# A change to a kernel

A Trainium2 kernel in raw Bass. Each change is traced through the code before it is run; then its result is given, and at the end why.

## The inputs

From the reference program:

~~~python
D_MODEL = 1024
BATCH = 1
SEQ = 1024
DEPTH = 2
DEC_BATCH = 8
DEC_SEQ = 4
PAST_LEN = 1024
PAGE_SIZE = 128
N_SELF = DEPTH // 2
MLSTM_HEADS = 8
MLSTM_DK = D_MODEL // 16
MLSTM_DV = D_MODEL // 8
MLSTM_CHUNK = 128
SB_HEADS = 16
SB_HEAD_DIM = D_MODEL // SB_HEADS
SB_BLOCK = 128
SB_BIAS_INIT = -6.0
D_FF = 4 * D_MODEL
EPS = 1e-6
kernel_name = 'yoco_mlstm_stickbreak_step'
_drawn_inputs = setup_inputs
def setup_inputs(seed: int = 0) -> dict:
    key = jax.random.key(seed)
    ks = jax.random.split(key, 24)
    f32 = jnp.float32
    n_pages = PAST_LEN // PAGE_SIZE
    n_used = DEC_BATCH * n_pages
    n_phys = n_used + (n_used + 3) // 4
    n_cross = DEPTH - N_SELF
    in_a = 2 * MLSTM_HEADS * MLSTM_DK + 2 * MLSTM_HEADS * MLSTM_DV + 2 * MLSTM_HEADS
    sbw = SB_HEADS * SB_HEAD_DIM
    def nrm(k, shape, scale=1.0):
        return jax.random.normal(k, shape, f32) * scale
    def gain(k, shape):
        return 1.0 + 0.02 * jax.random.normal(k, shape, f32)
    page_table = jax.random.permutation(ks[7], n_phys)[:n_used].reshape(DEC_BATCH, n_pages).astype(jnp.int32)
    return {
        'x_prompt': nrm(ks[0], (BATCH, SEQ, D_MODEL)),
        'x_sample': nrm(ks[1], (DEC_BATCH, DEC_SEQ, D_MODEL)),
        'state_c': nrm(ks[2], (N_SELF, DEC_BATCH, MLSTM_HEADS, MLSTM_DK, MLSTM_DV), 0.1),
        'state_n': nrm(ks[3], (N_SELF, DEC_BATCH, MLSTM_HEADS, MLSTM_DK), 0.1),
        'state_m': nrm(ks[4], (N_SELF, DEC_BATCH, MLSTM_HEADS)),
        'cache_k': nrm(ks[5], (n_phys, PAGE_SIZE, SB_HEADS, SB_HEAD_DIM)),
        'cache_v': nrm(ks[6], (n_phys, PAGE_SIZE, SB_HEADS, SB_HEAD_DIM)),
        'page_table': page_table,
        'norm_mix': gain(ks[8], (DEPTH, D_MODEL)),
        'norm_mlp': gain(ks[9], (DEPTH, D_MODEL)),
        'w_in_a': nrm(ks[10], (N_SELF, D_MODEL, in_a), D_MODEL ** -0.5),
        'b_i': nrm(ks[11], (N_SELF, MLSTM_HEADS), 0.1),
        'b_f': 3.0 + 3.0 * jax.random.uniform(ks[12], (N_SELF, MLSTM_HEADS), f32),
        'head_norm_a': gain(ks[13], (N_SELF, MLSTM_HEADS, MLSTM_DV)),
        'w_out_a': nrm(ks[14], (N_SELF, MLSTM_HEADS * MLSTM_DV, D_MODEL), (MLSTM_HEADS * MLSTM_DV) ** -0.5),
        'norm_kv': gain(ks[15], (D_MODEL,)),
        'w_kv': nrm(ks[16], (D_MODEL, 2 * sbw), D_MODEL ** -0.5),
        'w_q_b': nrm(ks[17], (n_cross, D_MODEL, sbw), D_MODEL ** -0.5),
        'w_out_b': nrm(ks[18], (n_cross, sbw, D_MODEL), sbw ** -0.5),
        'sb_bias': SB_BIAS_INIT + 0.5 * jax.random.normal(ks[22], (n_cross, SB_HEADS), f32),
        'w_up': nrm(ks[19], (DEPTH, D_MODEL, D_FF), D_MODEL ** -0.5),
        'w_down': nrm(ks[20], (DEPTH, D_FF, D_MODEL), D_FF ** -0.5),
        'norm_final': gain(ks[21], (D_MODEL,)),
    }
def setup_inputs(seed=0):
    import zlib
    import numpy as np
    out = dict(_drawn_inputs(seed))
    spreads = {}
    factors = {'head_norm_a': 5.031,
     'norm_kv': 8.189,
     'norm_final': 7.521,
     'cache_k': 3.092,
     'norm_mlp': 3.968}
    for name, (base, spread) in spreads.items():
        noise = np.random.default_rng([zlib.crc32(name.encode()), seed]).standard_normal(out[name].shape)
        drawn = base * np.exp(spread * noise) if base else spread * noise
        out[name] = __import__('jax').numpy.asarray(drawn.astype(out[name].dtype))
    for name, factor in factors.items():
        out[name] = (out[name] * factor).astype(out[name].dtype)
    return out
~~~

## The kernel

This version passes the check below. Parts that the changes do not touch are left out, as marked.

~~~python
from contextlib import ExitStack
import concourse.bass as bass
from concourse import mybir
ALU = mybir.AluOpType
ACT = mybir.ActivationFunctionType
AX = mybir.AxisListType
F32 = mybir.dt.float32
F32R = mybir.dt.float32r
BF16 = mybir.dt.bfloat16
I32 = mybir.dt.int32
P = 128
D = 1024
# ... lines 13 to 25 left out
PAGE, NPG = 128, 8
# ... lines 27 to 44 left out
class Pipe:
# ... lines 46 to 53 left out
    def leave(self, trips):
        assert self.n - self.start == self.per, (self.n - self.start, self.per)
# ... lines 56 to 62 left out
def weight_turns(eng, stages, panel):
    n = tiles = before = 0
    for turns, panels in stages:
        per, per_tiles = len(panels), sum(x[1] for x in panels)
        assert per % 2 == 0 or (turns == 1 and panels is stages[-1][1])
# ... lines 68 to 74 left out
        before = panels[-1][1]
        if turns > 1:
            with eng.Fori(1, turns) as i:
                turn(i, before)
        n, tiles = n + per * turns, tiles + per_tiles * turns
# ... lines 80 to 106 left out
    def panel(i, n, in_slot, slot, tiles, src, gain=None):
# ... lines 108 to 116 left out
    for slot, (ap, _) in enumerate(head.panels):
# ... lines 118 to 121 left out
    for slot, (_, gain) in enumerate(head.panels):
# ... lines 123 to 136 left out
def dense_panel(pe, m, w, n, slot, before, x_ready=None):
# ... lines 138 to 143 left out
def dense_first(pe, m, w, n, slot, before, x, between=None, at=KT // 2, bank0=0):
# ... lines 145 to 148 left out
    for k in range(KT):
        if k == at and between is not None:
# ... lines 151 to 994 left out
                if x == 0 and p:
                    dve.wait_ge(num_in, 3 * p)
                    dve.wait_ge(state_out, 64 * p)
                for i, cb in enumerate(range(*TRIO_P[x])):
                    add = m.bank[7][:, i * DA:(i + 1) * DA]
                    if cb == 0:
                        dve.tensor_copy(C[:, 1, :], add).then_inc(c_ready, 1)
                    else:
                        dve.wait_ge(c_ready, NC * p + cb)
                        dve.scalar_tensor_tensor(out=C[:, cb + 1, :], in0=C[:, cb, :], scalar=decb[:, p, cb:cb + 1],
                                                 in1=add, op0=ALU.mult, op1=ALU.add).then_inc(c_ready, 1)
            def add_states_sample(p, x):
                dve.wait_ge(dcs_ready, 3 * p + x + 1)
                if x == 0:
                    dve.wait_ge(num_in, 3 * p + 3)
                for i, b in enumerate(range(*TRIO_S[x])):
                    last = dve.scalar_tensor_tensor(out=Cs[p % 2][:, b, :], in0=Cs[p % 2][:, b, :], scalar=decb[:, p, NC + b:NC + b + 1],
                                                    in1=m.bank[2][:, i * DA:(i + 1) * DA], op0=ALU.mult, op1=ALU.add)
                last.then_inc(cs_ready, 1)
            def sums(p):
                dve.wait_ge(num_out, 3 * p + 3)
                step(dve.scalar_tensor_tensor(out=den[:, :, :], in0=num[:, :, :, DV], scalar=-1.0, in1=num[:, :, :, DV],
                                              op0=ALU.mult, op1=ALU.max))
                step(dve.tensor_tensor(den[:, :, :], den[:, :, :], tokg[:, :, 64 + 2 * p:64 + 2 * p + 2].rearrange("p c h -> p h c"), ALU.max))
                step(dve.reciprocal(den[:, :, :], den[:, :, :]))
                step(dve.tensor_tensor(den2[:, :, :], den[:, :, :], den[:, :, :], ALU.mult))
                for h2 in range(2):
                    dve.wait_ge(sq_ready, 4 * p + 2 * h2 + 2)
                    dve.tensor_reduce(ss[:, h2, 0:NC], m.sq[h2][:, 0:SEQ].rearrange("p (c e) -> p c e", e=DV), AX.X, ALU.add)
                    step(dve.tensor_reduce(ss[0:NS, h2, NC:NB], sqs[:, h2:h2 + 1, :], AX.X, ALU.add))
                dve.tensor_tensor(ss[:, :, :], ss[:, :, :], den2[:, :, :], ALU.mult).then_inc(ss_ready, 1)
            def scale_heads(p):
                dve.wait_ge(r_ready, 2 * p + 2)
                step(dve.tensor_tensor(den[:, :, :], den[:, :, :], ss[:, :, :], ALU.mult))
                for h2 in range(2):
                    hv = num[:, h2, :, 0:DV]
                    dve.tensor_tensor(hv, hv, den[:, h2, :].unsqueeze(2).broadcast_to([P, NB, DV]), ALU.mult).then_inc(hn_ready, 1)
            def gate_out(x):
                _, p, (h2, g) = x
                b0, nb = GROUPS[g]
                dve.wait_ge(turned, TURN_NO[x] + 1)
                dve.wait_ge(o_ready, 2 * p + h2 + 1)
                t0, n = (b0 * P, nb * P) if b0 < NC else (SEQ, NS)
                gate = m.h[:, 2 * p + h2, t0:t0 + n]
                dve.scalar_tensor_tensor(out=gate, in0=m.bank[5 + TURN_NO[x] % 2][:, 0:n], scalar=ghead[:, 2 * p + h2:2 * p + h2 + 1],
                                         in1=gate, op0=ALU.mult, op1=ALU.mult).then_inc(turn_read_dve, 1)
            for p in range(HP + 1):
                if p:
                    sums(p - 1)
                if p == HP:
                    scale_heads(p - 1)
                for i, (x, fill) in enumerate(PLANS[p]):
                    if x[0] == "wsp":
                        weigh_queries(p, x[2])
                    elif x[0] == "scores":
                        if x[2] == 0:
                            weigh_keys(p)
                        weigh_scores(p, x[2])
                    elif x[0] == "dc":
                        add_states(p, x[2])
                    elif x[0] == "dcs":
                        add_states_sample(p, x[2])
                    elif x[0] == "out":
                        gate_out(x)
                    for t, part in fill:
                        if part == len(THIRDS) - 1:
                            read_out(tau_of(p, t))
                    if i == 4 and 0 < p < HP:
                        scale_heads(p - 1)
def mixer_b(nc, m, own):
    PAIRS = HB // 2
    GROUPS = [(0, 4), (4, 4), (8, 1)]
    SLOTS, RING = NC, 8
    PB, PAGES = 8, 2
    HALF = NPG // 2
    TILE_AT = [7, 6, 5, 4, 3, 2, 1, 0]
    CHUNKS = [[(512, (t + 1) * P), (0, 512)] if t >= 4 else [(0, (t + 1) * P)] for t in TILE_AT]
    CHUNK0 = [sum(len(x) for x in CHUNKS[:n]) for n in range(SLOTS + 1)]
    PACKS = [[(c, min(2, t + 1 - 2 * c)) for c in range(t // 2, -1, -1)] for t in TILE_AT]
    PACK0 = [sum(len(x) for x in PACKS[:n]) for n in range(SLOTS + 1)]
# ... lines 1075 to 1081 stand in the diff
    TILES = 3 * NT
    assert sum(THIRDS_AT) == TILES * len(THIRDS)
    EARLY, LAST = -2, SLOTS * PAIRS + 1
    def at(table, s, default=None):
        out = []
        for back in (-1, 0, 1):
            p, n = s // SLOTS - back, s % SLOTS + back * SLOTS
            if 0 <= p < PAIRS and n in table:
                out.append((p, table[n]))
        return out
    def turns_of(s):
        p, n = divmod(s, SLOTS)
        rows = [(kind, q, y) for q, kind in at(ROWS_AT, s) for y in range(3)]
        rows += [("new", q, g) for q, g in at(NEW_AT, s)]
        pages = [("page", p, (g, half, j)) for p, (g, half) in at(KEYS_AT, s) for j in range(SG)]
        last = s - PACK_AFTER
        packs = []
        if 0 <= last < SLOTS * PAIRS:
            p, n = divmod(last, SLOTS)
            packs = [("pack", p, (n, c)) for c in range(len(PACKS[n]))]
        sat = [("sat", p, (g, x)) for p, g in at(SAT_AT, s) for x in range(3)]
        out = []
        for i in range(max(len(pages), len(packs))):
            out += pages[i:i + 1] + packs[i:i + 1]
        return rows + out + sat + [("ys", p, g) for p, g in at(YS_AT, s)]
    TURNS = [x for s in range(EARLY, LAST) for x in turns_of(s)]
    TURN_NO = {x: i for i, x in enumerate(TURNS)}
    with ExitStack() as c:
        sb = own.tensor
        q, k = [sb(f"q{i}", [P, T]) for i in range(2)], [sb(f"k{i}", [P, T]) for i in range(2)]
        vst = sb("v_next", [P, T])
        krow, vrow = sb("k_rows", [P, NB, P]), [sb(f"v_rows{i}", [P, NB, P]) for i in range(2)]
        a = [sb(f"weights{i}", [P, 512]) for i in range(RING)]
        aT = [sb(f"weights_t{i}", [P, 512]) for i in range(2)]
        sticks = [m.sq[i] for i in range(2)]
        a_s, omb_s = sb("weights_sample", [P, T]), m.acc
        asT = sb("weights_sample_t", [P, NB, P])
        pages = [sb(f"pages{i}", [P, PAGES, P]) for i in range(PB)]
        kpT = [sb(f"page_keys_t{i}", [P, 512]) for i in range(SG)]
        qd = sb("q_sample", [P, SB, ROWS])
        ys = sb("y_sample_rows", [P, P])
        bias, nbias = sb("bias", [P, HB]), sb("minus_bias", [P, HB])
        sbias, nsbias = sb("bias_sample", [P, PAIRS]), sb("minus_bias_sample", [P, PAIRS])
        w, s = m.heads[2].w, m.heads[2].s
        spilled = m.heads[2].spilled
        landed, filled, chain = own.sem("b_landed"), own.sem("fills"), own.sem("dve_step")
        turned, turn_read = own.sem("turned"), own.sem("turn_read")
        stored_v, stored_k = own.sem("v_rows_stored"), own.sem("k_rows_stored")
        z_ready, gates_ready, scanned, a_ready = own.sem("z_ready"), own.sem("gates_ready"), own.sem("scanned"), own.sem("weights_ready")
        pv_ready, y_ok = own.sem("pv_ready"), own.sem("y_tile")
        page_in, v_used = [own.sem(f"pages_in{i}") for i in range(PB)], own.sem("value_pages_used")
        qd_ready, zs_done, gates_s = own.sem("q_sample_ready"), own.sem("zs_by_seq"), own.sem("gates_s_ready")
        scanned_s, as_ready = own.sem("scanned_s"), own.sem("weights_s_ready")
        pvs_done, ys_read, ys_ok = own.sem("pvs_by_seq"), own.sem("ys_rows_ready"), own.sem("ys_tile")
        wq_v = m.d["w_q_b"][0].rearrange("(k p) (m j) -> m p k j", p=P, j=P)
        wkv_v = m.d["w_kv"].rearrange("(k p) (m j) -> m p k j", p=P, j=P)
        panels = []
        for pp in range(PAIRS):
            panels += [(lambda i, pp=pp: wq_v[pp], NT, m.g_mix[1]),
                       (lambda i, pp=pp: wkv_v[pp], NT, m.g_kv),
                       (lambda i, pp=pp: wkv_v[pp + 8], NT, m.g_kv)]
        kp_d, vp_d = (x[0].rearrange("(c p) (q h) e -> q p c (h e)", p=P, h=2) for x in (m.d["k_prompt"], m.d["v_prompt"]))
        ks_d, vs_d = (x.rearrange("b t (q h) e -> q (b t) (h e)", h=2) for x in (m.d["k_sample"], m.d["v_sample"]))
        ck_d, cv_d = (x.rearrange("(b g) s (q h) e -> q b s g (h e)", b=2 * SB, h=2) for x in (m.k_pages, m.v_pages))
        block = c.enter_context(nc.Block())
        def hr(h2):
            return slice(h2 * DH, (h2 + 1) * DH)
        def quad(j):
            return slice(j * ROWS, (j + 1) * ROWS)
        QUARTERS = NPG // PAGES
        LOADS = 2 * SB * QUARTERS
        def load_of(l):
            p, x = divmod(l, LOADS)
            g, x = divmod(x, LOADS // 2)
            kind, x = divmod(x, LOADS // 4)
            if kind == 0:
                half, x = divmod(x, 2 * SG)
                j, part = divmod(x, 2)
                return p, "keys", g, 2 * half + part, j
            quarter, j = divmod(x, SG)
            return p, "values", g, quarter, j
# ... lines 1163 to 1173 left out
        def _(eng):
# ... lines 1175 to 1186 left out
            def load_page(l):
                p, kind, g, quarter, j = load_of(l)
                if l >= PB:
# ... lines 1190 to 1192 left out
                    else:
                        eng.wait_ge(v_used, (pu * 2 + gu) * QUARTERS + qu + 1)
# ... lines 1195 to 1202 left out
            for slot in range(EARLY, LAST):
                for p, n in at(WEIGHTS_AT, slot):
                    if 3 * p + n < len(panels):
                        weights(3 * p + n)
                used = len(at(KEYS_AT, slot)) * 2 * SG + len(at(VALUES_AT, slot)) * SG * QUARTERS
# ... lines 1208 to 1211 left out
                for p, kind in at(STORES_AT, slot):
                    rows, prompt, sample, stored = (vrow[p % 2], vp_d, vs_d, stored_v) if kind == "values" else (krow, kp_d, ks_d, stored_k)
# ... lines 1214 to 1233 left out
        def _(pe):
# ... lines 1235 to 1265 left out
            def turn(x):
# ... lines 1267 to 1271 left out
                if kind in ("values", "keys"):
                    b0, nb = GROUPS[e]
                    if kind == "values" and e == 0:
                        pe.wait_ge(w.tile_free[0], (p + 1) * TILES)
                    src = vst if kind == "values" else k[p % 2]
# ... lines 1277 to 1285 left out
                            col = (part * PAGES + i) * P
                            last = pe.transpose(bank[:, col:col + P], pages[l % PB][:, i, :], m.ident[:, :])
                elif kind == "new":
                    pe.wait_ge(w.tile_free[0], p * TILES + 2 * NT)
                    pe.wait_ge(qd_ready, p * 2 + 2)
                    for j in range(SG):
                        pe.matmul(bank[quad(j), 0:NS], qd[:, SG * e + j, :], k[p % 2][:, SEQ:T], start=True, stop=False,
                                  skip_group_check=True)
                    last = pe.matmul(bank[:, 0:NS], m.identb[:, :], m.new_mask[:, e, :], start=False, stop=True,
                                     skip_group_check=True)
                elif kind == "pack":
                    n, y = e
                    c, blocks = PACKS[n][y]
                    if y == 0 or c == 1:
                        pe.wait_ge(a_ready, unit_no(p, n, 1 if len(CHUNKS[n]) > 1 and c < 2 else 0, 1) + 1)
                    for i in range(blocks):
                        for h2 in range(2):
                            col = (2 * i + h2) * P
                            last = pe.transpose(bank[:, col:col + P], a_block(p, n, 2 * c + i, h2), m.ident[:, :])
                elif kind == "sat":
                    g, part = e
                    if part == 0:
                        pe.wait_ge(as_ready, 2 * (p * 2 + g + 1))
                    if part < 2:
                        for i in range(4):
                            last = pe.transpose(bank[:, i * P:(i + 1) * P], a_s[:, (4 * part + i) * P:(4 * part + i + 1) * P],
                                                m.ident[:, :])
                    else:
                        last = pe.transpose(bank[0:NS, 0:P], a_s[:, SEQ:T], m.ident[:, :])
                else:
                    pe.wait_ge(ys_read, p * 2 + e + 1)
                    last = pe.transpose(bank[:, 0:P], ys[:, :], m.ident[:, :])
                last.then_inc(turned, 1)
            def follow(y):
                kind, p, e = y
                if kind == "page" and e[2] == SG - 1:
                    g, half, _ = e
                    pe.wait_ge(turn_read, TURN_NO[y] + 1)
                    if half == 0:
                        pe.wait_ge(qd_ready, p * 2 + 2)
                        pe.wait_ge(w.tile_free[0], NT)
                        if p or g:
                            pe.wait_ge(ys_read, p * 2 + g)
                    else:
                        pe.wait_ge(gates_s, p * 4 + g * 2 + 1)
                    for j in range(SG):
                        last = pe.matmul(m.bank[2][quad(j), :], qd[:, SG * g + j, :], kpT[j][:, :], start=True, stop=True,
                                         skip_group_check=True)
                    last.then_inc(zs_done, 1)
                elif kind == "pack":
                    n, x = e
                    c, blocks = PACKS[n][x]
                    no = p * PACK0[SLOTS] + PACK0[n] + x
                    pe.wait_ge(turn_read, TURN_NO[y] + 1)
                    if x == 0 and (p or n):
                        pe.wait_ge(y_ok, p * SLOTS + n)
                    for i in range(blocks):
                        kb = 2 * c + i
                        for h2 in range(2):
                            col = (2 * i + h2) * P
                            last = pe.matmul(m.bank[7][hr(h2), 0:P], vrow[p % 2][:, kb, hr(h2)], aT[no % 2][:, col:col + P],
                                             start=(x == 0 and i == 0), stop=(c == 0 and i == blocks - 1), skip_group_check=True)
                    last.then_inc(pv_ready, 1)
            def values(p, g, quarter):
                if quarter == 0:
                    pe.wait_ge(turn_read, TURN_NO["sat", p, (g, 2)] + 1)
                    pe.wait_ge(gates_s, p * 4 + g * 2 + 2)
                for j in range(SG):
                    l = load_no(p, "values", g, quarter, j)
                    pe.wait_ge(page_in[l % PB], 16 * (l // PB + 1))
                for i in range(PAGES):
                    for j in range(SG):
                        l = load_no(p, "values", g, quarter, j)
                        last = pe.matmul(m.bank[2][quad(j), 0:P], asT[:, quarter * PAGES + i, quad(j)], pages[l % PB][:, i, :],
                                         start=(quarter == 0 and i == 0), stop=False, skip_group_check=True)
                last.then_inc(v_used, 1)
                if quarter == QUARTERS - 1:
                    for j in range(SG):
                        last = pe.matmul(m.bank[2][quad(j), 0:P], asT[0:NS, NC, quad(j)], vrow[p % 2][0:NS, NC, :], start=False,
                                         stop=True, skip_group_check=True)
# ... lines 1366 to 1372 stand in the diff
                    z(p, n, 0)
                before = None
                for i, y in enumerate(turns_of(slot)):
                    turn(y)
                    if fill:
                        third(p, d)
                        d, fill = d + 1, fill - 1
                    if i == 1 and lower:
                        z(p, n, 1)
                    if before is not None:
                        follow(before)
                    before = y
# ... lines 1385 to 1390 stand in the diff
                if before is not None:
# ... lines 1392 to 1397 stand in the diff
            for e in range(NT, TILES):
                pe.wait_ge(w.split, e // NT + 1)
                if e >= NT + 2:
                    pe.wait_ge(w.tile_free[0], e - 1)
                slot = (e // NT) % 2
                dense_tile(pe, m.whi[slot], m.wlo[slot], KT, 0, m.xhi, m.xlo, e % NT, m.bank[e % 2])\
                    .then_inc(w.tile_ready, 1)
                if e == 2 * NT - 1:
                    turns(EARLY, 0, 0)
            turns(EARLY + 1, 0, 0)
            for slot in range(LAST):
                p, n = divmod(slot, SLOTS)
                turns(slot, THIRDS_AT[n] if p < PAIRS - 1 else 0, sum(THIRDS_AT[:n]))
        @block.scalar
        def _(act):
            def gates(p, n, x, h2):
                c0, c1 = CHUNKS[n][x]
                act.wait_ge(z_ready, p * CHUNK0[SLOTS] + CHUNK0[n] + x + 1)
                u, head = unit_no(p, n, x, h2), 2 * p + h2
                if u >= RING:
                    pu, nu, xu, _ = UNITS[u - RING]
                    upper = len(CHUNKS[nu]) > 1 and xu == 0
                    act.wait_ge(turned, TURN_NO["pack", pu, (nu, len(PACKS[nu]) - (3 if upper else 1))] + 1)
                if x == 0 and u >= 2:
                    act.wait_ge(a_ready, u - 1)
                zb, skip = m.bank[3 + h2], int(c0 == 0)
                act.activation(a[u % RING][:, 0:c1 - c0], zb[:, 0:c1 - c0], ACT.Sigmoid, bias=bias[:, head:head + 1])
                act.activation(sticks[h2][:, c0 + skip - 1:c1 - 1], zb[:, skip:c1 - c0], ACT.Sigmoid,
                               bias=nbias[:, head:head + 1], scale=-1.0).then_inc(gates_ready, 1)
            def gates_sample(p, g, x):
                act.wait_ge(zs_done, p * 4 + g * 2 + x + 1)
                cols = slice(512 * (1 - x), 512 * (1 - x) + 512)
                act.activation(a_s[:, cols], m.bank[2][:, :], ACT.Sigmoid, bias=sbias[:, p:p + 1])
                act.activation(omb_s[:, cols], m.bank[2][:, :], ACT.Sigmoid, bias=nsbias[:, p:p + 1], scale=-1.0).then_inc(gates_s, 1)
            def read_turn(y):
                kind, p, e = y
                act.wait_ge(turned, TURN_NO[y] + 1)
                bank = m.bank[5 + TURN_NO[y] % 2]
                if kind in ("values", "keys"):
                    b0, nb = GROUPS[e]
                    n = P if e < 2 else NS
                    if kind == "values":
                        if e == 0 and p >= 2:
                            act.wait_ge(pv_ready, (p - 1) * PACK0[SLOTS])
                            act.wait_ge(pvs_done, (p - 1) * 2)
                            act.wait_ge(stored_v, 32 * (p - 1))
                        dst = vrow[p % 2]
                    else:
                        if e == 0 and p:
                            act.wait_ge(stored_k, 32 * p)
                        dst = krow
                    src = bank[0:n, :].rearrange("p (j e) -> p j e", e=P)[:, 0:nb, :]
                    act.copy(dst[0:n, b0:b0 + nb, :], src).then_inc(turn_read, 1)
                elif kind == "page":
                    g, half, j = e
                    if j == 0 and (p or g or half):
                        act.wait_ge(zs_done, p * 4 + g * 2 + half)
                    act.copy(kpT[j][:, :], bank[:, :]).then_inc(turn_read, 1)
                elif kind == "new":
                    if p or e:
                        pu, gu = (p, 0) if e else (p - 1, 1)
                        act.wait_ge(turned, TURN_NO["sat", pu, (gu, 2)] + 1)
                        act.wait_ge(as_ready, 2 * (p * 2 + e))
                    act.activation(a_s[:, SEQ:T], bank[:, 0:NS], ACT.Sigmoid, bias=sbias[:, p:p + 1])
                    act.activation(omb_s[:, SEQ:T], bank[:, 0:NS], ACT.Sigmoid, bias=nsbias[:, p:p + 1], scale=-1.0)\
                        .then_inc(turn_read, 1)
                elif kind == "pack":
                    n, c = e
                    no, width = p * PACK0[SLOTS] + PACK0[n] + c, PACKS[n][c][1] * 2 * P
                    if no >= 2:
                        act.wait_ge(pv_ready, no - 1)
                    act.copy(aT[no % 2][:, 0:width], bank[:, 0:width]).then_inc(turn_read, 1)
                elif kind == "sat":
                    g, part = e
                    if part == 0 and (p or g):
                        act.wait_ge(pvs_done, p * 2 + g)
                    if part < 2:
                        act.copy(asT[:, 4 * part:4 * part + 4, :], bank[:, :].rearrange("p (j e) -> p j e", e=P))\
                            .then_inc(turn_read, 1)
                    else:
                        act.copy(asT[0:NS, NC, :], bank[0:NS, 0:P]).then_inc(turn_read, 1)
                else:
                    for h2 in range(2):
                        dst = m.h[hr(h2), p, SEQ + SG * ST * e:SEQ + SG * ST * (e + 1)].rearrange("p (j t) -> p j t", t=ST)
                        src = bank[hr(h2), 0:P].rearrange("p (j r) -> p j r", j=SG)[:, :, 0:2 * ST]
                        ins = act.copy(dst, src.rearrange("p j (t h) -> p j t h", h=2)[:, :, :, h2])
                    ins.then_inc(turn_read, 1)
            def rows_sample(p, g):
                act.wait_ge(pvs_done, p * 2 + g + 1)
                if p or g:
                    pu, gu = (p, 0) if g else (p - 1, 1)
                    act.wait_ge(turned, TURN_NO["ys", pu, gu] + 1)
                act.copy(ys[:, :], m.bank[2][:, 0:P]).then_inc(ys_read, 1)
            for slot in range(EARLY, LAST):
                p, n = divmod(slot, SLOTS)
                turns = turns_of(slot)
                tiles = 0 <= p < PAIRS
                lower = tiles and len(CHUNKS[n]) > 1
                due = [(x, h2) for x in range(len(CHUNKS[n])) for h2 in range(2)] if tiles else []
                if due:
                    gates(p, n, *due.pop(0))
                for i, y in enumerate(turns):
# ... lines 1500 to 1505 stand in the diff
                    act.wait_ge(landed, 48)
                    act.wait_ge(chain, 2)
                if turns and turns[-1][0] == "page" and turns[-1][2][2] == SG - 1:
# ... lines 1509 to 1516 stand in the diff
            dve.wait_ge(s.rs, 1)
            def read_out(tau, bank):
                p, e = divmod(tau, TILES)
                j, t = divmod(e, NT)
                ts = slice(t * TW, (t + 1) * TW)
                dve.wait_ge(w.tile_ready, tau + 1)
                if j == 0:
                    ins = dve.scalar_tensor_tensor(out=q[p % 2][:, ts], in0=bank[:, 0:TW], scalar=DH ** -0.5,
                                                   in1=m.rs[:, ts], op0=ALU.mult, op1=ALU.mult)
                else:
                    if j == 2 and t == 0 and p:
                        dve.wait_ge(turned, TURN_NO["values", p - 1, 2] + 1)
                    ins = dve.tensor_tensor(k[p % 2][:, ts] if j == 1 else vst[:, ts], bank[:, 0:TW], m.rs[:, ts], ALU.mult)
                ins.then_inc(w.tile_free[0], 1)
            def sample_queries(p):
                dve.wait_ge(w.tile_free[0], p * TILES + NT)
                if p:
                    dve.wait_ge(zs_done, p * 4)
                    dve.wait_ge(turned, TURN_NO["new", p - 1, 1] + 1)
                for h2 in range(2):
                    dst = qd[hr(h2), :, 0:2 * ST].rearrange("p b (t h) -> p b t h", h=2)[:, :, :, h2]
                    dve.tensor_copy(dst, q[p % 2][hr(h2), SEQ:T].rearrange("p (b t) -> p b t", t=ST)).then_inc(qd_ready, 1)
            def chain_of(p, n, x):
                c0, c1 = CHUNKS[n][x]
                u = unit_no(p, n, x, 0)
                lo, hi = max(c0 - 1, 0), c1 - 1
                for h2 in range(2):
                    stick = sticks[h2][:, lo:hi][:, ::-1]
                    dve.wait_ge(gates_ready, u + h2 + 1)
                    dve.tensor_tensor_scan(stick, stick, m.zero[:, 0:1].broadcast_to([P, hi - lo]),
                                           sticks[h2][:, hi:hi + 1] if x else 1.0, ALU.mult, ALU.add).then_inc(scanned, 1)
                top = c1 if x else c1 - 1
                for h2 in range(2):
                    dve.wait_ge(scanned, u + h2 + 1)
                    at_ = a[(u + h2) % RING][:, 0:top - c0]
                    dve.tensor_tensor(at_, at_, sticks[h2][:, c0:top], ALU.mult).then_inc(a_ready, 1)
            def chain_sample(p, g, part):
                c0, c1 = ((512, T), (0, 512))[part]
                one_less = omb_s[:, c0:c1][:, ::-1]
                dve.wait_ge(gates_s, p * 4 + g * 2 + part + 1)
                if part == 0:
                    dve.wait_ge(turn_read, TURN_NO["new", p, g] + 1)
                dve.tensor_tensor_scan(one_less, one_less, m.zero[:, 0:1].broadcast_to([P, c1 - c0]),
                                       omb_s[:, c1:c1 + 1] if part else 1.0, ALU.mult, ALU.add).then_inc(scanned_s, 1)
                dve.wait_ge(scanned_s, 2 * (p * 2 + g) + part + 1)
                top = c1 if part else T - 1
                dve.tensor_tensor(a_s[:, c0:top], a_s[:, c0:top], omb_s[:, c0 + 1:top + 1], ALU.mult).then_inc(as_ready, 1)
            def run_out(p, n):
                tile = TILE_AT[n]
                dve.wait_ge(pv_ready, p * PACK0[SLOTS] + PACK0[n + 1])
                dve.tensor_copy(m.h[:, p, tile * P:(tile + 1) * P], m.bank[7][:, 0:P]).then_inc(y_ok, 1)
            for tau in range(TILES):
                read_out(tau, m.bank[5 + tau if tau < NT else tau % 2])
                if tau == NT - 1:
                    dve.wait_ge(filled, 1)
                    sample_queries(0)
                if tau == NT + 1:
                    dve.wait_ge(landed, 48)
                    dve.tensor_scalar(nbias[:, :], bias[:, :], -1.0, None, ALU.mult).then_inc(chain, 1)
                    dve.tensor_scalar(nsbias[:, :], sbias[:, :], -1.0, None, ALU.mult).then_inc(chain, 1)
            chain_sample(0, 0, 0)
            for slot in range(LAST + 1):
                p, n = divmod(slot, SLOTS)
                last = slot - PACK_AFTER - 1
                if 0 <= last < SLOTS * PAIRS:
                    run_out(*divmod(last, SLOTS))
                for pc, g in at(SUMS_AT, slot):
                    chain_sample(pc, g, 1)
                done = []
                if p < PAIRS - 1:
                    d = sum(THIRDS_AT[:n])
                    done = [(p + 1) * TILES + x // len(THIRDS) for x in range(d, d + THIRDS_AT[n]) if x % len(THIRDS) == len(THIRDS) - 1]
                if p < PAIRS:
                    chain_of(p, n, 0)
                for tau in done[0:1]:
                    read_out(tau, m.bank[tau % 2])
                if p < PAIRS and len(CHUNKS[n]) > 1:
                    chain_of(p, n, 1)
                for tau in done[1:]:
                    read_out(tau, m.bank[tau % 2])
                for pc, g in at(LATER_AT, slot):
                    chain_sample(pc, g, 0)
                for pq, _ in at(QUERIES_AT, slot):
                    if pq:
                        sample_queries(pq)
def out_and_mlp(nc, m, own, w_out, w_up, w_down, gain, gather, head, after, norm_after):
    with ExitStack() as c:
# ... lines 1604 to 1646 left out
        def _(pe):
# ... lines 1648 to 1683 left out
            if norm_after:
# ... lines 1685 to 1688 left out
                dense_first(pe, m, after.w, 0, 0, 0, after.s.x, between=sums, at=KT - 2, bank0=5)
# ... lines 1690 to 1862 left out
~~~

## The check

Each version is built for the chip and then run in the instruction-level simulator with its race detector on. The run must end, and the outputs must be finite and agree with the reference within bounds. A version can fail by a data race, a semaphore race, a deadlock, NaN or inf, wrong values, a read of memory that it has not written, or a refusal by the build. The simulator fills memory that was never written with NaN and refuses most reads of bytes that still belong to an earlier tile.

## Change 1, to the kernel above

~~~diff
--- before.py
+++ after.py
@@ -1075,7 +1075,8 @@
     PACK_AFTER, ROWS_AT = 1, {0: "values", 5: "keys"}
     KEYS_AT, NEW_AT = {-2: (0, 0), -1: (0, 1), 2: (1, 0), 3: (1, 1)}, {-2: 0, 2: 1}
     QUERIES_AT, LATER_AT, SUMS_AT, SAT_AT, VALUES_AT, YS_AT = {-3: 0}, {-1: 0, 3: 1}, {0: 0, 4: 1}, {0: 0, 4: 1}, {1: 0, 5: 1}, {2: 0, 6: 1}
-    VALUES_AFTER = {0: [0], 1: [1], 3: [2]}
+    VALUES_AFTER = {0: [0, 1], 3: [2]}
+    LAST_VALUES_AT, LAST_AFTER = {2: 0, 6: 1}, 1
     WEIGHTS_AT, STORES_AT = {0: 4, 1: 5, 4: 6}, {2: "values", 6: "keys"}
     THIRDS_AT = [4, 2, 2, 2, 4, 4, 4, 5]
     THIRDS = [(0, 3), (3, 6), (6, 8)]
@@ -1366,7 +1367,7 @@
                     last.then_inc(pvs_done, 1)
             def turns(slot, fill, d):
                 p, n = divmod(slot, SLOTS)
-                quarters = [(q, g, x) for q, g in at(VALUES_AT, slot) for x in range(QUARTERS)]
+                quarters = [(q, g, x) for q, g in at(VALUES_AT, slot) for x in range(QUARTERS - 1)]
                 tiles = 0 <= p < PAIRS
                 lower = tiles and len(CHUNKS[n]) > 1
                 if tiles:
@@ -1385,6 +1386,9 @@
                     for x in VALUES_AFTER.get(i, ()):
                         if x < len(quarters):
                             values(*quarters[x])
+                    if i == LAST_AFTER:
+                        for q, g in at(LAST_VALUES_AT, slot):
+                            values(q, g, QUARTERS - 1)
                 while fill:
                     third(p, d)
                     d, fill = d + 1, fill - 1
@@ -1392,6 +1396,7 @@
                     follow(before)
                 if len(turns_of(slot)) < 2 and lower:
                     z(p, n, 1)
+                assert len(turns_of(slot)) > LAST_AFTER or not at(LAST_VALUES_AT, slot)
                 placed = sum(len(x) for i, x in VALUES_AFTER.items() if i < len(turns_of(slot)))
                 for y in quarters[placed:]:
                     values(*y)
@@ -1500,6 +1505,9 @@
                     read_turn(y)
                     if due and (due[0][0] == 0 or i):
                         gates(p, n, *due.pop(0))
+                    if i == LAST_AFTER + 1 - (turns[LAST_AFTER + 1:][:1] in [[("ys", q, g)] for q, g in at(LAST_VALUES_AT, slot)]):
+                        for q, g in at(LAST_VALUES_AT, slot):
+                            rows_sample(q, g)
                     if i and turns[i - 1][0] == "page" and turns[i - 1][2][2] == SG - 1:
                         gates_sample(turns[i - 1][1], *turns[i - 1][2][:2])
                 if slot == EARLY:
@@ -1509,8 +1517,6 @@
                     gates_sample(turns[-1][1], *turns[-1][2][:2])
                 for x, h2 in due:
                     gates(p, n, x, h2)
-                for q, g in at(VALUES_AT, slot):
-                    rows_sample(q, g)
         @block.vector
         def _(dve):
             dve.wait_ge(spilled, 16 * KT)
~~~

### Trace

1. The diff, hunk by hunk.
 - Constants: `VALUES_AFTER` becomes `{0: [0, 1], 3: [2]}`. New names are `LAST_VALUES_AT = {2: 0, 6: 1}` and `LAST_AFTER = 1`.
 - PE `quarters`: `range(QUARTERS - 1)`, so slots 1 and 5 issue quarters 0 to 2 of the sample value product (bank 2, `asT`, `pages`, `v_used`).
 - PE loop: at `i == 1` of slots 2 and 6, `values(q, g, 3)` runs (bank 2, `pvs_done`).
 - PE: an assert that such a slot has more than one turn.
 - ACT loop: `rows_sample` runs at i = 2, or at i = 1 when turn 2 is the `ys` turn (bank 2, `ys`, `ys_read`).
 - ACT slot end: the old `rows_sample` at `VALUES_AT` slots is removed.

2. Coverage of the quarters. `NPG // PAGES` = 4 quarters. `VALUES_AT = {1: 0, 5: 1}`, so `quarters` has three entries there.
 - Slot 1 turns are the packs of tile 7: c = 3, 2, 1, 0, which is 4. After i = 0 come quarters 0 and 1; after i = 3 comes quarter 2. `placed` = 3 and nothing remains.
 - Slot 5 has 3 key rows and 2 packs of tile 3, so 5 turns and the same placement.
 - Quarter 3 follows at slots 2 and 6, and `pvs_done` still rises once per (p, g), in the same order.

 For slot −2, `at(LAST_VALUES_AT, -2)` gives p = 0 with n = −2, which is not in the table. Slot 64 gives p = 7 with n = 8, also absent. All 16 groups are served once.

3. Turn lists where the new code acts.
 - Slot 2 of any pair: `new(p,1)`, page 0, pack 0, page 1, pack 1, page 2, pack 2, page 3, pack 3, `ys(p,0)`: 10 turns.
 - Slot 6 of p < 7: `new(p+1,0)`, page 0, pack 0, page 1, pack 1, page 2, page 3, `ys(p,1)`.
 - Slot 62 (p = 7): no next pair, so pack 0, pack 1, `ys(7,1)`.

 The assert holds, the shortest list being 3. In slot 62 `turns[2:][:1]` is `[("ys", 7, 1)]`, equal to the list built from `at`, so the index is 2 − 1 = 1. Elsewhere turn 2 is a pack and the index is 2. Each index is reached.

4. Is there a cycle between PE and ACT in slot 2? PE runs turn 0, turn 1, `z(p, n, 1)`, a `follow(new)` that does nothing, then `values(p, 0, 3)`, then turn 2. ACT reads turn 0, then turn 1, with gates between, then turn 2, then waits `pvs_done >= p * 2 + 1`. That increment precedes PE's turn 2, so ACT's wait asks only for work already ahead of the turn it has just read.
 The lower `z` presumably needs the upper gates to have left banks 3 and 4; its body is left out. ACT issues those gates at slot start and after i = 0. The gate after i = 1 needs that `z`, which PE issues before `values`. No cycle on the printed lines.

5. Slot 62: PE runs turn(pack 0), turn(pack 1), and `follow(pack 0)`, which waits `turn_read` from ACT's i = 0. Then comes `values(7, 1, 3)`. ACT reads pack 1 and runs `rows_sample(7, 1)`; `ys_read` reaches 16. PE turn 2 is `ys`, waiting `7 * 2 + 1 + 1` = 16. Had the index stayed 2, ACT would have waited for that turn first; the conditional index prevents it.

6. Could the page ring lock up? Loads for pair 0: keys g 0 are 0–15, values g 0 are 16–31 (quarter 3 is 28–31), keys g 1 start at 32. `PB` = 8. Load 32 reuses the slot of 24, so 32–35 wait for quarter 2, done in slot 1. Loads 36–39 wait for quarter 3.
 Page turn j reads 32+2j and 33+2j. Page 0, before quarter 3 on PE, needs 32 and 33 only; page 2 is the first to need 36 and comes at i = 5. Loads 28–31 wait for quarter 1 (20–23), also done.
 Group 1 repeats this: page 0 of the next pair needs 64 and 65, which wait for 56 and 57, in quarter 2. Had the split left quarter 2 behind as well, page 0 would have blocked; it does not.

7. Does the loading engine, held longer at 36–39, withhold something PE needs first? The refill lines 1208–1211 are left out, so its lookahead cannot be read exactly. By the printed order weights are issued before a slot's page loads. Slots 1 and 5 thus place weights 3p+5 and 3p+6 (slot 4) ahead of the hold. The stores of slots 2 and 6 come after it, but ACT waits for `stored_v` and `stored_k` only at rows turns of later pairs. Nothing printed between quarter 2 and quarter 3 needs them.

8. Bank 2 between quarters 2 and 3. Quarter 0 starts with `start=True` at i = 0; later parts use `start=False`. The Trainium skill's PSUM page says a `first_mm` write clears the bits of the whole bank in its quadrants, so a stray start there would lose partial sums.
 PE's work in between is packs into bank 7, transposes and the `new` matmuls into banks 5 and 6, scores in banks 3 and 4, and dense tiles read from `m.bank[tau % 2]`. The next start in bank 2 is `follow` of page 3 at i = 8 (slot 2) or i = 7 (slot 6), after quarter 3. No bits are cleared mid-group.

9. Bank 2 between engines. The page matmul for half 0 waits `ys_read >= p * 2 + g`: for (p, 1) that is 2p+1, given by `rows_sample(p, 0)` after its copy. For (p+1, 0) it is 2p+2, given by `rows_sample(p, 1)`. ACT gets there at i = 2 without needing PE's later `follow`. Before quarter 0, PE waits `gates_s` for both halves. The PSUM collision rule on that page is therefore met by semaphores, not by queue position.

10. Operands that now live longer.
 - `asT`: ACT rewrites it at `sat` part 0 in slot 4 or slot 0, under `act.wait_ge(pvs_done, p * 2 + g)`, which counts the new quarter 3.
 - `vrow[p % 2]`: rewritten for p ≥ 2 after `pvs_done >= (p - 1) * 2`, covering pair p − 2's last quarter.
 - `ys`: `rows_sample` waits for the preceding `ys` turn, in slot 6 of the pair before or slot 2 of this one; both precede it.
 - `a_s` columns from `SEQ` on are rewritten by `new(p,1)` during slot 2, but `values` reads `asT`, not `a_s`.

11. Other readers of the moved counts. The final `ys` turn of slots 2 and 6 waits for `ys_read`, now met earlier in the same slot. `v_used` keeps its order of quarters, so thresholds `(pu * 2 + gu) * QUARTERS + qu + 1` still name the same events. The loop names `q, g` in `turns` and in the ACT body shadow nothing used there as buffers: `z` and `third` keep their own scopes. Operands are unchanged in shape and memory, and no space is added.

12. Weighing. No fault was found. The riskiest access is quarter 3's accumulation in bank 2 one slot later, beside the score matmuls of the next group; `pe.wait_ge(ys_read, p * 2 + g)` closes it, with PE order keeping the group unbroken. The chief remainder is the left-out refill loop and the bodies of `z` and `third`. The forecast is a pass.

Verdict before the run: it passes the check (chance of passing: 88 in 100).

### Result

The version passed the check. It also gave the right result on a Trainium2 chip.

## Why change 1 passed

A near version deadlocked:

~~~text
DeadlockException: Deadlock detected!
simulate(): machine quiescent with 44 timeline(s) still parked — deadlock:
  core 0 I-17354: parked on SemWait { wait: SyncWait { sync_type: semaphore, id: 200, ant_name: Some("p4_ys_rows_ready"), wait_mode: sem_ge_imm, wait_value: Some(16), wait_reg: None }, receive_overhead_ns: 29 }
  core 0 I-19520: parked on SemWait { wait: SyncWait { sync_type: semaphore, id: 175, ant_name: Some("p4_turned"), wait_mode: sem_ge_imm, wait_value: Some(414), wait_reg: None }, receive_overhead_ns: 8 }
[cut]
~~~

From that version to this one:

~~~diff
--- before.py
+++ after.py
@@ -1506,5 +1506,5 @@
                     if due and (due[0][0] == 0 or i):
                         gates(p, n, *due.pop(0))
-                    if i == LAST_AFTER + 1:
+                    if i == LAST_AFTER + 1 - (turns[LAST_AFTER + 1:][:1] in [[("ys", q, g)] for q, g in at(LAST_VALUES_AT, slot)]):
                         for q, g in at(LAST_VALUES_AT, slot):
                             rows_sample(q, g)
~~~

The fragile place is where ACT runs `rows_sample` in a short slot. PE's `ys` turn waits `ys_read` at `p * 2 + e + 1`, and ACT supplies that increment in `rows_sample`. ACT must therefore call it before `read_turn` of that same `ys` turn, because `read_turn` waits `turned`.

In slot 62 the next pair is absent, so the turns are two packs and then `ys(7,1)` at index 2. The near version always used `i == LAST_AFTER + 1`, which is 2, and ACT read turn 2 before calling `rows_sample(7, 1)`.

Its message fits. One timeline, likely PE, waits `p4_ys_rows_ready` for 16, which is 7 * 2 + 1 + 1. Another, likely ACT, waits `p4_turned` for 414. Each pair has 52 turns, 416 in all. Two packs follow `ys(7,1)`, so its number is 413 and its wait is 414. Each waits for the other.

The changed condition subtracts one when turn 2 is the `ys` turn, so ACT copies after turn 1. PE has issued quarter 3 by then, at its own `i == LAST_AFTER`, so `pvs_done` can reach 16. In the other slots turn 2 is a pack and index 2 is safe.

The rule comes from the code: a producer must not wait, earlier in its own queue, for what its consumer does with the product.

The trace in hindsight. The forecast was right. Step 5 decided it: it traced slot 62, obtained `ys_read` 16, and said that with index 2 "ACT would have waited for that turn first", which is what the near version's run shows. Step 7 rested on the left-out refill loop, and step 4 on the left-out body of `z` ("presumably"). The passing run settles those doubts for this program in the simulator. The chip run gave the right result, without testing each wait on its own. Step 12 named bank 2 as the riskiest access; the run that failed points to the ACT index of step 5 instead.

To carry over. When a producing call moves to a fixed index in a loop of unequal turn lists, run the shortest list by hand, here the last pair's, and check that the call still comes before its own engine waits on the turn that consumes it.
